# A change to a kernel

A Trainium2 kernel in Tile. Each change is traced through the code before it is run; then its result is given, and at the end why.

## The inputs

From the reference program:

~~~python
D_MODEL = 1024
BATCH = 1
SEQ = 512
DEPTH = 2
HEAD_DIM = 64
CONV_CH = D_MODEL // 4
CONV_WIDTH = 31
ATT_WIDTH = 3 * D_MODEL // 8
N_ATT_HEADS = ATT_WIDTH // HEAD_DIM
DILATION_PAIRS = ((128, 1), (512, 4), (2048, 16))
ATT_BLOCK = 128
ALIBI_MAX_EXP = 8.0
MASK_VALUE = -1e30
REC_WIDTH = 3 * D_MODEL // 8
REC_KEY_DIM = 64
REC_VAL_DIM = 64
N_REC_HEADS = REC_WIDTH // REC_VAL_DIM
REC_KEY_WIDTH = N_REC_HEADS * REC_KEY_DIM
REC_CHUNK = 64
F_TINY = 1e-30
MIX_WIDTH = CONV_CH + ATT_WIDTH + REC_WIDTH
IN_SPLITS = (CONV_CH, CONV_CH, ATT_WIDTH, ATT_WIDTH, ATT_WIDTH,
             REC_KEY_WIDTH, REC_KEY_WIDTH, REC_KEY_WIDTH, REC_WIDTH, REC_WIDTH)
IN_COLS = sum(IN_SPLITS)
D_FF = ((8 * D_MODEL // 3 + 127) // 128) * 128
FFN_CONV_WIDTH = 3
N_MOD = 6
EPS = 1e-6
kernel_name = "hybrid_conv_dilattn_hgrn2_encoder"
_drawn_inputs = setup_inputs
def setup_inputs(seed: int = 0) -> dict:
    key = jax.random.key(seed)
    ks = jax.random.split(key, 18)
    f32 = jnp.float32
    D = D_MODEL
    def nrm(k, shape, scale):
        return jax.random.normal(k, shape, f32) * scale
    return {
        "x": nrm(ks[0], (BATCH, SEQ, D), 1.0),
        "c": nrm(ks[1], (BATCH, D), 1.0),
        "w_ada": nrm(ks[2], (DEPTH, D, N_MOD * D), 0.5 * D ** -0.5),
        "b_ada": nrm(ks[3], (DEPTH, N_MOD * D), 0.02),
        "norm1_w": 1.0 + nrm(ks[4], (DEPTH, D), 0.05),
        "w_in": nrm(ks[5], (DEPTH, D, IN_COLS), D ** -0.5),
        "conv_a_w": nrm(ks[6], (DEPTH, CONV_WIDTH, CONV_CH), CONV_WIDTH ** -0.5),
        "conv_a_b": nrm(ks[7], (DEPTH, CONV_CH), 0.02),
        "ln_a_w": 1.0 + nrm(ks[8], (DEPTH, CONV_CH), 0.05),
        "ln_a_b": nrm(ks[9], (DEPTH, CONV_CH), 0.02),
        "lb_gamma": nrm(ks[10], (DEPTH, 2, REC_KEY_WIDTH), 1.0),
        "rec_norm_w": 1.0 + nrm(ks[11], (DEPTH, REC_WIDTH), 0.05),
        "w_out": nrm(ks[12], (DEPTH, MIX_WIDTH, D), MIX_WIDTH ** -0.5),
        "norm2_w": 1.0 + nrm(ks[13], (DEPTH, D), 0.05),
        "w_up": nrm(ks[14], (DEPTH, D, 2 * D_FF), D ** -0.5),
        "conv_f_w": nrm(ks[15], (DEPTH, FFN_CONV_WIDTH, 2 * D_FF), FFN_CONV_WIDTH ** -0.5),
        "w_down": nrm(ks[16], (DEPTH, D_FF, D), D_FF ** -0.5),
        "final_norm_w": 1.0 + nrm(ks[17], (D,), 0.05),
    }
def setup_inputs(seed=0):
    import zlib
    import numpy as np
    out = dict(_drawn_inputs(seed))
    spreads = {}
    factors = {'norm1_w': 3.777,
     'conv_a_b': 8.0,
     'ln_a_w': 21.875,
     'ln_a_b': 49.546,
     'lb_gamma': 4.865,
     'rec_norm_w': 6.388,
     'norm2_w': 8.0}
    for name, (base, spread) in spreads.items():
        noise = np.random.default_rng([zlib.crc32(name.encode()), seed]).standard_normal(out[name].shape)
        drawn = base * np.exp(spread * noise) if base else spread * noise
        out[name] = __import__('jax').numpy.asarray(drawn.astype(out[name].dtype))
    for name, factor in factors.items():
        out[name] = (out[name] * factor).astype(out[name].dtype)
    return out
~~~

## The kernel

This version passes the check below. Parts that the changes do not touch are left out, as marked.

~~~python
from contextlib import ExitStack
import numpy as np
import concourse.bass as bass
import concourse.tile as tile
from concourse import mybir
from concourse.masks import make_identity
F32 = mybir.dt.float32
F32R = mybir.dt.float32r
U8 = mybir.dt.uint8
AF = mybir.ActivationFunctionType
ALU = mybir.AluOpType
AX = mybir.AxisListType
PSUM = bass.MemoryType.PSUM
L = 2
D = 1024
T = 512
KD = D // 128
NIN = 28
NFF = 22
NH = 6
EPS = 1e-6
TINY = 1e-30
CW = 31
BW = 896
A_VAL, A_GATE, Q_ATT, K_ATT, V_ATT, Q_REC, Z_F, Z_B, I_REC, G_REC = 0, 2, 4, 7, 10, 13, 16, 19, 22, 25
FIRST = [I_REC, A_GATE, Z_F, Z_B, Q_REC, G_REC]
REST = [A_VAL, A_GATE + 1, A_VAL + 1, Q_ATT, K_ATT, V_ATT,
        Z_F + 1, Z_B + 1, Q_REC + 1, I_REC + 1, G_REC + 1, Q_ATT + 1, K_ATT + 1, V_ATT + 1,
        I_REC + 2, G_REC + 2, Q_REC + 2, Z_F + 2, Z_B + 2, Q_ATT + 2, K_ATT + 2, V_ATT + 2]
UPFIRST = 3
GROUPS = [(0, 5), (5, 10), (10, 14), (14, 18), (18, 22)]
OUT1, OUT2 = [5, 2, 6, 3], [0, 1, 4, 7]
H2 = T // 2
BUFFERS = dict(wr=(4, 3), wh=(4, 4), wl=(4, 4), hx=(4, 8), qk=(4, 3), PT=(4, 4), KK=(4, 1), QQ=(4, 1), S=(4, 1),
               TT=(6, 1), ao=(2, 2), vr=(2, 2), va=(2, 1), bias=(4, 2), wa=(4, 1), tmp=(2, 5), P=(2, 2), sc=(1, 1),
               ap=(4.25, 1), acc=(2, 2), sm=(0.03125, 8), km=(2, 1), gs=(2, 3), qr=(2, 2), t2=(2, 2))
ORDER = ["wh", "wl", "wa", "bias", "wr", "tmp", "km", "P", "ap", "acc", "gs", "qr", "vr", "va", "ao", "t2", "sc",
         "hx", "PT", "TT", "qk", "KK", "QQ", "S", "sm"]
MTAG = ["qk", "PT", "KK", "QQ", "S", "TT"]
P_N1, P_BADA, P_CW, P_CB, P_LW, P_LB, P_RW, P_N2, P_FW = 0, 8, 56, 118, 120, 122, 124, 127, 135
P_LAYER = P_FW + 3 * 2 * NFF
P_FINAL = L * P_LAYER
P_GAM = P_FINAL + 8
NPAR = P_GAM + 2 * L * 3
def mix(ap, off, dims):
    return bass.AP(tensor=ap.tensor, offset=ap.offset + off, ap=[ap.ap[0]] + [list(d) for d in dims])
def size(ap):
    n = 1
    for d in ap.shape[1:]:
        n *= d
    return n
def span(ap):
    lo = hi = ap.offset % ap.ap[0][0]
    for s, n in ap.ap[1:]:
        if s > 0:
            hi += s * (n - 1)
        else:
            lo += s * (n - 1)
    return lo, hi
SLACK = 0.5
LAG = 5
ADAF = 0.2
WAR = 0.1
CM = 1.0
CP = 2.5
FINE = 1
WA = 5
SM = 0.2
HK = 8
L0 = 1
BP = 0.5
WM = 4
ADAG = 0.0
ADAH = 0.0
ADAI = 0.0
EV = 0.5
RP = 1.0
AP = 2.0
DM = 1.0
ADAP = 1.0
ADAM = 2.0
BIAS = 0.8
NPE = 5
ADA_ORDER = list(range(16, 24)) + [x for k in range(8) for x in (32 + k, 24 + k)]
ADA_PE = [t for i, t in enumerate(ADA_ORDER) if (i + 1) * NPE // 24 > i * NPE // 24]
class Clock:
    SETS = {AF.Exp: "exp", AF.Sigmoid: "sig", AF.Sqrt: "sqrt", AF.Gelu: "gelu"}
    def __init__(self):
        self.t = dict(PE=0.0, DVE=0.0, ACT=0.0, POOL=0.0)
        self.w = {}
        self.last = {}
        self.avail = {}
        self.psum = set()
        self.set = None
    @staticmethod
    def hop(a, b):
        if a == "PE":
            return 0.0 if b == "PE" else 0.2
        return 0.0 if a == "DMA" else 0.33 if b == "PE" else 0.13
    def written(self, ap, eng=None):
        lo, hi = span(ap)
        return max((t + self.hop(e, eng) for a, b, t, e in self.w.get(ap.tensor.name, ())
                    if a <= hi and lo <= b), default=None)
# ... lines 104 to 119 left out
        ps = any(a.tensor.name in self.psum for a in ins + [out])
# ... lines 121 to 136 left out
    def __init__(self, clock, real, name):
        self.clock, self.real, self.name = clock, real, name
    def __getattr__(self, op):
        f = getattr(self.real, op)
        def call(*a, **k):
            r = f(*a, **k)
            out = k["out"] if "out" in k else a[0]
            aps = [v for v in list(a) + list(k.values()) if isinstance(v, bass.AP)]
            outs = [out] + ([k["accum_out"]] if "accum_out" in k else [])
            ins = [v for v in aps if all(v is not o for o in outs)]
            func = k.get("func", next((v for v in a if isinstance(v, type(AF.Exp))), None))
            self.clock.issue(self.name, self.clock.cost(self.name, op, out, ins, k, func), outs, ins)
            return r
        return call
class Kernel:
    def __init__(self, ctx, tc, a):
        self.tc, self.nc, self.a = tc, tc.nc, a
        nc = self.nc
        self.clk = Clock()
# ... lines 156 to 159 left out
        def pool(name, bufs, **kw):
            return ctx.enter_context(tc.tile_pool(name=name, bufs=bufs, **kw))
        self.one = pool("one", 1)
        self.ps = pool("ps", 1, space=PSUM)
# ... lines 164 to 172 left out
    def place(self):
        for tag in ORDER:
            for o in self.free_slots[tag]:
                self.one.tile([128, o["size"]], F32, tag=o["name"], name=o["name"] + "_0")
    def sb(self, shape, tag, dt=F32):
        q = [o for t in ([tag] if isinstance(tag, str) else tag) for o in self.free_slots[t]]
        o = min(q, key=lambda x: x["last"])
        self.free_slots[o["tag"]].remove(o)
        self.count += 1
        t = o["pool"].tile([128, o["size"]], dt, tag=o["name"], name=f"{o['name']}_{self.count}")
        name = t.tensor.name
        self.slot[name] = o
        if o["pool"] is self.ps:
            self.clk.psum.add(name)
        self.clk.avail[name] = o["last"] + WAR
        n = 1
        for d in shape[1:]:
            n *= d
        v = t[:, :n]
        if len(shape) == 3:
            v = v.rearrange("p (a b) -> p a b", b=shape[2])
        elif len(shape) == 4:
            v = v.rearrange("p (a b c) -> p a b c", b=shape[2], c=shape[3])
        return v
    def pst(self, tag, shape=(128, 512)):
        return self.sb(list(shape), tag)
    def give(self, *tiles):
        for t in tiles:
            o = self.slot.pop(t.tensor.name)
            o["last"] = max(o["last"], self.clk.last.get(t.tensor.name, 0.0))
            self.free_slots[o["tag"]].append(o)
    def room(self, tags, n=1):
        q = [x for tag in ([tags] if isinstance(tags, str) else tags) for x in self.free_slots[tag]]
        if len(q) < n:
            return None
        return sorted(x["last"] for x in q)[n - 1]
    def dma(self, out, in_, eng=None):
        (eng or self.nc.sync).dma_start(out=out, in_=in_)
        c = self.clk
        sb = out if in_.tensor.name in self.a_names else in_
        t = max(c.t.get("DMA", 0.0), c.t["PE"], c.written(sb) or 0.0, c.avail.get(sb.tensor.name, 0.0)) + size(sb) * sb.shape[0] * 4 / 350e3
        c.t["DMA"] = t
        if sb is out:
            lo, hi = span(out)
            c.w.setdefault(out.tensor.name, []).append((lo, hi, t + (4.5 if eng is self.nc.gpsimd else 2.4), "DMA"))
        c.last[sb.tensor.name] = t + 2.0
    def shift(self, out, in_):
        self.nc.sync.dma_start(out=out.bitcast(F32), in_=in_.bitcast(F32))
        c = self.clk
        t = max(c.t.get("DMA", 0.0), c.t["PE"], c.written(in_) or 0.0) + size(in_) * in_.shape[0] * 4 / 350e3
        c.t["DMA"] = t
        lo, hi = span(out)
        c.w.setdefault(out.tensor.name, []).append((lo, hi, t + 2.4, "DMA"))
        c.last[out.tensor.name] = t + 2.4
    def mm(self, out, lhsT, rhs, start, stop, **kw):
        self.nc.tensor.matmul(out, lhsT=lhsT, rhs=rhs, start=start, stop=stop, **kw)
        n, m = size(out), out.shape[0]
        c = 0.009 + n * 0.000408 if rhs.dtype == F32R else n * 0.00168 * {32: 0.5, 64: 0.51}.get(m, 1.0)
        self.clk.issue("PE", c, [out], [lhsT, rhs])
    def transpose(self, out, in_):
        self.nc.tensor.transpose(out, in_, self.ident)
        self.clk.issue("PE", 0.109, [out], [in_])
    def spawn(self, gen, prio, slack=0.0):
        th = dict(gen=gen, prio=prio, need=(), slack=slack)
        self.threads.append(th)
        self.threads.sort(key=lambda x: x["prio"])
        return th
# ... lines 240 to 263 left out
    def advance(self, th):
        try:
            th["need"] = next(th["gen"])
        except StopIteration:
            th["over"] = True
            self.threads.remove(th)
    def run_threads(self):
        now = 0.0
        while self.threads:
            now = max(now, self.clk.t["PE"])
            best = None
            for th in self.threads:
# ... lines 276 to 278 left out
                if r <= now + 0.05:
                    best = (r, th)
                    break
                if best is None or r < best[0]:
                    best = (r, th)
            assert best, "every thread waits"
            now = max(now, best[0])
            self.advance(best[1])
    def queue_chunks(self, chunks, wide):
        self.chunks, self.wide, self.cur_chunk = chunks, wide, 0
        self.raw, self.wt, self.loaded = {}, {}, set()
    def load_chunk(self, i):
        t = self.sb([128, 1024], "wr")
        src = self.chunks[i]
        self.dma(t[:, :src.shape[1]], src)
        self.raw[i] = t[:, :src.shape[1]]
    def loader(self):
        for i in range(len(self.chunks)):
            if i not in self.loaded:
                yield ("wr",)
                self.loaded.add(i)
                self.load_chunk(i)
    def splitter(self):
        for i in range(len(self.chunks)):
            more = MTAG + ["bias", "wa", "ap"] if i in self.wide else []
            yield (lambda: 0.0 if i in self.raw and i <= self.cur_chunk + (WA if i in self.wide else 3) else None,)
            t = self.raw.pop(i)
            yield (t, [["wh"] + more, 1], [["wl"] + more, 1])
            hi = self.sb([128, 1024], ["wh"] + more, F32R)[:, :t.shape[1]]
            self.copy(hi, t)
            yield (hi, DM, [["wl"] + more, 1])
            lo = self.sb([128, 1024], ["wl"] + more, F32R)[:, :t.shape[1]]
            self.v.tensor_tensor(out=lo, in0=t, in1=hi.bitcast(F32), op=ALU.subtract)
            self.give(t)
            self.wt[i] = (hi, lo)
    def next_chunks(self, n=1):
        i = self.cur_chunk
        self.cur_chunk += n
        yield (lambda: 0.0 if all(j in self.wt for j in range(i, i + n)) else None,)
        return [self.wt.pop(j) for j in range(i, i + n)]
    def faster(self, out, in_, act, dve):
        c = self.clk
        w = c.written(in_) or 0.0
        ps = in_.tensor.name in c.psum
        n = size(in_)
        ta = max(c.t["ACT"], w) + 0.000833 * n + (0.05 if ps else 0.093)
        td = max(c.t["DVE"], w) + (0.00104 if ps else 0.00053) * n + 0.07
        (act if ta <= td + BIAS else dve)()
    def scaled(self, out, in_, scale):
        self.faster(out, in_, lambda: self.s.activation(out, in_, AF.Copy, scale=scale),
                    lambda: self.v.tensor_scalar(out, in_, scale, None, ALU.mult))
    def shifted(self, out, in_, bias):
        self.faster(out, in_, lambda: self.s.activation(out, in_, AF.Identity, bias=bias),
                    lambda: self.v.tensor_scalar(out, in_, bias, None, ALU.add))
    def copy(self, out, in_):
        self.faster(out, in_, lambda: self.s.copy(out, in_), lambda: self.v.tensor_copy(out, in_))
    def block(self, ps, w, c0, act, first, last, start=None):
        wh, wl = w
        ah, al = act
        s = slice(c0, c0 + 128)
        wide = size(ps) > H2
# ... lines 340 to 347 left out
    def split_act(self, src, tile2):
        self.copy(tile2[:, 0], src)
        self.v.tensor_tensor(out=tile2[:, 1], in0=src, in1=tile2[:, 0].bitcast(F32), op=ALU.subtract)
    def setup(self):
        nc, one = self.nc, self.one
        def const(name, shape, value):
            t = one.tile(shape, F32, name=name)
            nc.gpsimd.memset(t, value)
            return t
        self.x = [one.tile([128, T], F32, name=f"x{k}") for k in range(KD)]
        self.par = one.tile([128, NPAR], F32, name="par")
        self.cb = one.tile([128, D], F32, name="cb")
        self.msk = one.tile([128, 5, 128], U8, name="msk")
        self.eps = const("eps", [128, 1], EPS)
        self.onesD = const("onesD", [128, 128], 1.0 / D)
        self.mean32 = const("mean32", [128, 1], 1.0 / 32)
        self.onesC = const("onesC", [128, 128], 1.0 / 256)
        self.ident = one.tile([128, 128], F32, name="ident")
        make_identity(nc, self.ident)
        self.dummy = one.tile([128, 1], F32, name="dummy")
        self.st = [const(f"st{d}", [128, 3, 128], 0.0) for d in range(2)]
        self.mod = [one.tile([128, 48], F32, name=f"mod{l}") for l in range(L)]
        self.amul = [one.tile([128, 16], F32, name=f"amul{l}") for l in range(L)]
        self.cT = one.tile([128, 2, KD], F32, name="cT")
        self.lb = one.tile([128, 3, 2, 6], F32, name="lb")
    def bounds(self):
        g = self.par[:, P_GAM:P_GAM + 12].rearrange("p (l j) -> p l j", l=2)
        yield (self.par, lambda: self.clk.written(self.h[KD - 1]))
        lw = self.one.tile([128, 3, 6], F32, name="lw")
        v = self.v
        v.tensor_tensor(out=lw[:, 0], in0=g[:, 0], in1=g[:, 1], op=ALU.max)
        for l in range(2):
            v.tensor_tensor(out=lw[:, 1 + l], in0=g[:, l], in1=lw[:, 0], op=ALU.subtract)
        yield (lw[:, 1:3],)
        self.s.activation(lw[:, 1:3], lw[:, 1:3], AF.Exp)
        yield (lw[:, 1:3],)
        v.tensor_tensor(out=lw[:, 0], in0=lw[:, 1], in1=lw[:, 2], op=ALU.add)
        v.reciprocal(lw[:, 0], lw[:, 0])
        for l in range(2):
            v.tensor_tensor(out=lw[:, 1 + l], in0=lw[:, 1 + l], in1=lw[:, 0], op=ALU.mult)
        v.tensor_tensor(out=lw[:, 2], in0=lw[:, 1], in1=lw[:, 2], op=ALU.add)
        for l in range(2):
            v.tensor_tensor(out=self.lb[:, 0, l], in0=lw[:, 1 + l], in1=lw[:, 1], op=ALU.subtract)
        v.tensor_scalar(self.lb[:, 1], self.lb[:, 0], -1.0, 1.0, ALU.mult, ALU.add)
        v.tensor_scalar(self.lb[:, 2], self.lb[:, 0], -1.0, TINY, ALU.mult, ALU.add)
    def masks(self):
        yield ("PT", lambda: self.clk.written(self.h[KD - 1]))
        t = self.sb([128, 5, 128], "PT")
        self.dma(t, self.a["masks"])
        yield (t,)
        self.copy(self.msk, t)
        self.give(t)
    def pcol(self, l, off, i=0):
        c = l * P_LAYER + off + i
        return self.par[:, c:c + 1]
    def ada_load(self, l, t, tag, eng=None):
        w = self.sb([128, D], tag)
        if l == 0 and t in ADA_PE:
            self.dma(w, self.a["w_sh0"][KD + ADA_PE.index(t)].rearrange("p k c -> p (k c)"), eng)
        else:
            self.dma(w, self.a["w_ada"][l, t], eng)
        return w
    def ada_tile(self, l, t, w):
        self.v.tensor_tensor_reduce(out=w, in0=w, in1=self.cb, scale=1.0, scalar=self.pcol(l, P_BADA, t),
                                    op0=ALU.mult, op1=ALU.add, accum_out=self.mod[l][:, t:t + 1])
        self.ada_mul(l, t)
        self.give(w)
    def ada_pe(self, l, t, w):
        w = w.rearrange("p (k c) -> p k c", c=128)
        ps = self.pst("m")
# ... lines 418 to 422 left out
        u = self.sb([128, 128], "tmp")
# ... lines 424 to 432 left out
    def ada_mul(self, l, t):
        k = t % 8
        if t // 8 in (1, 4):
            j = 0 if t // 8 == 1 else 8
            nw = self.pcol(l, P_N1 if j == 0 else P_N2, k)
            self.v.scalar_tensor_tensor(self.amul[l][:, j + k:j + k + 1], self.mod[l][:, t:t + 1], 1.0, nw,
                                        ALU.add, ALU.mult)
# ... lines 440 to 455 left out
    def sq_acc(self, k, acc, s):
        if k == 0:
            self.s.activation(acc[:, s], self.x[k][:, s], AF.Square)
            return ()
        sq = self.sb([128, T], "tmp")
        self.s.activation(sq[:, s], self.x[k][:, s], AF.Square)
        return (sq,)
    def sq_add(self, sq, acc, s):
        for t in sq:
            self.v.tensor_tensor(out=acc[:, s], in0=acc[:, s], in1=t[:, s], op=ALU.add)
            self.give(t)
    def preload(self, func):
        self.s.activation(self.dummy, self.eps, func)
    def rstd(self, sums, s):
        yield tuple(t[:, s] for t in sums) + ("m2", "tmp", "sm")
        ps = self.pst("m2", [128, 2, 512])
        self.mean_sq(ps[:, 0], sums, s, True, True)
        d = yield from self.roots(ps[:, 0], s)
        yield from self.spread(ps[:, 1], d)
        self.give(d)
        yield (ps[:, 1, :s.stop - s.start],)
        return ps
    def mean_sq(self, ps, sums, s, first, last):
        n = (s.stop - s.start) // 128
        for j, t in enumerate(sums):
            for i in range(n):
                c = s.start + 128 * i
                self.mm(ps[:, i:i + 1], t[:, c:c + 128], self.onesD[:, :1], first and i + j == 0,
                        last and i == n - 1 and j == len(sums) - 1)
    def roots(self, ps, s):
        n = (s.stop - s.start) // 128
        m = self.sb([128, n], "sm")
        yield (ps[:, :n],)
        self.s.activation(m, ps[:, :n], AF.Sqrt, bias=self.eps)
        yield (m,)
        self.v.reciprocal(m, m)
        d = self.sb([128, n, 128], "tmp")
        for i in range(n):
            self.v.tensor_scalar(d[:, i], self.ident, m[:, i:i + 1], float(D), ALU.mult, ALU.mult)
        self.give(m)
        return d
    def spread(self, ps, d):
        for i in range(0, d.shape[1], 2):
            yield (d[:, i:i + 2],)
            self.mm(ps[:, 128 * i:128 * i + 256], self.onesD, d[:, i:i + 2].rearrange("p i t -> p (i t)"), True, True)
    def modulate(self, l, which, k, r, h2, s):
        base = 24 * which
        sh = self.mod[l][:, base + k:base + k + 1]
        am = self.amul[l][:, 8 * which + k:8 * which + k + 1]
        u = self.sb([128, T], "tmp")
        self.v.scalar_tensor_tensor(u[:, s], self.x[k][:, s], am, r, ALU.mult, ALU.mult)
        self.s.activation(h2[:, 0, s], u[:, s], AF.Identity, bias=sh)
        yield
        self.v.scalar_tensor_tensor(h2[:, 1, s], u[:, s], sh, h2[:, 0, s].bitcast(F32), ALU.add, ALU.subtract)
        self.give(u)
        yield
    def out_thread(self, k, r, s):
        o = self.x[k]
        self.v.scalar_tensor_tensor(o[:, s], o[:, s], self.par[:, P_FINAL + k:P_FINAL + k + 1], r,
                                    ALU.mult, ALU.mult)
        self.dma(self.a["out"][:, k, s], o[:, s])
# ... lines 517 to 562 left out
                self.h.append(self.sb([128, 2, T], "hx", F32R))
# ... lines 564 to 603 left out
    def tile_gemm(self, acts, done=()):
        w, = yield from self.next_chunks()
        yield ([self.gtags],)
        ps = self.pst(self.gtags)
        for k, act in enumerate(acts):
            yield (w[0], w[1], act[0], act[1])
            yield from self.block(ps, w, k * 128, act, k == 0, k == len(acts) - 1)
            if done:
                self.give(done[k])
        self.give(*w)
        return ps
    def residual(self, l, off, n, ps, s=slice(0, T)):
        g = self.mod[l][:, off + n:off + n + 1]
        self.v.scalar_tensor_tensor(self.x[n][:, s], ps[:, s], g, self.x[n][:, s], ALU.mult, ALU.add)
        self.give(ps)
    def start(self):
# ... lines 620 to 622 left out
        self.sc, self.sh = {}, {}
        def load_ada(k):
            self.sc[k] = self.ada_load(0, 8 + k, tags)
            self.sh[k] = self.sb([128, KD, 128], tags)
            self.dma(self.sh[k], a["w_sh0"][k])
# ... lines 628 to 636 left out
        self.h = [self.sb([128, 2, T], "hx", F32R) for _ in range(KD)]
        crep = self.sb([128, KD, 32], "sc")
        self.s.activation(self.cT[:, 1], self.cT[:, 0], AF.Sigmoid)
        v.tensor_tensor(out=self.cT[:, 0], in0=self.cT[:, 0], in1=self.cT[:, 1], op=ALU.mult)
        diag = self.sb([128, KD, 128], "TT")
# ... lines 642 to 645 left out
        v.tensor_copy(crep, self.cT[:, 0].unsqueeze(2).to_broadcast([128, KD, 32]))
        def more():
            for k in range(3, KD):
                yield ([tags, 2],)
                load_ada(k)
# ... lines 651 to 656 left out
                sq = self.sb([128, T], "tmp")
# ... lines 658 to 684 left out
        def scales():
            for k in range(KD):
                yield (lambda: 0.0 if k in self.sc else None,)
                yield (self.sc[k], self.cb, SM)
                self.ada_tile(0, 8 + k, self.sc.pop(k))
# ... lines 690 to 710 left out
        def mods():
            for k in range(KD):
                for s in (halves if k < HK else [slice(0, T)]):
                    yield (self.amul[0][:, k:k + 1], self.mod[0][:, k:k + 1], acc[:, s], "tmp", DM)
                    m = self.modulate(0, 0, k, acc[:, s], self.h[k], s)
                    next(m)
                    yield (self.h[k][:, 0, s],)
                    next(m)
            self.give(acc)
# ... lines 720 to 734 left out
        for n, ps in zip(FIRST, pss):
# ... lines 736 to 752 left out
        yield from self.last_group(l, 16, [self.mixed[k] for k in OUT2], (l, 1))
    def finish_mixed(self, k, src):
        yield (lambda: 0.0 if self.open else None,)
        yield ("hx", src)
        t = self.sb([128, 2, T], "hx", F32R)
        self.copy(t[:, 0], src)
        yield (t[:, 0], DM)
        self.v.tensor_tensor(out=t[:, 1], in0=src, in1=t[:, 0].bitcast(F32), op=ALU.subtract)
        self.give(src)
        self.mixed[k] = (t[:, 0], t[:, 1])
    def evac(self, l, n, ps):
        cur, v, sc = self.cur, self.v, self.s
# ... lines 765 to 776 left out
            t = self.sb([128, T], "tmp")
# ... lines 778 to 780 left out
        elif n >= Z_F:
            d, p = (0, n - Z_F) if n < Z_B else (1, n - Z_B)
            yield (ps, "tmp") + (("KK", "TT") if d == 0 else (lambda: 0.0 if ("KK", p) in cur else None,))
            s = self.sb([128, T], "tmp")
            if d == 0:
                cur["KK", p] = self.sb([128, 2, T], "KK")
                cur["TT", p] = self.sb([128, 3, T], "TT")
            KK, TT = cur["KK", p], cur["TT", p]
# ... lines 789 to 799 left out
            self.give(s)
            yield (KK[:, d], DM)
            self.scaled(KK[:, d], KK[:, d], oml)
            if d:
                cur["zb", p] = True
        elif n >= V_ATT:
            p = n - V_ATT
            yield (ps, "tmp")
            t = self.sb([128, T], "tmp")
            self.copy(t, ps)
            self.give(ps)
            cur["Va", p] = self.spawn(self.to_tokens(t, "va"), 0, SLACK)
            yield (lambda: 0.0 if ("qa", p) in cur and ("ka", p) in cur else None,)
            self.spawn(self.att(l, p), AP, SLACK)
        elif n >= Q_ATT:
            q = n < K_ATT
            p = n - Q_ATT if q else n - K_ATT
            own = [slice(0, 64), slice(64, 128)]
            if q:
                yield (ps, "qk")
                t = self.sb([128, 2, T], "qk", F32R)
                for hd in range(2):
                    sc.activation(t[own[hd], hd], ps[own[hd]], AF.Copy, scale=-0.125)
                for hd in range(2):
                    yield (t[:, hd], DM)
                    v.scalar_tensor_tensor(t[own[1 - hd], hd], ps[own[hd]], -0.125, t[own[hd], hd].bitcast(F32),
                                           ALU.mult, ALU.subtract)
            else:
                yield (ps, ["qk", 2])
                t = [self.sb([128, 2, T], "qk", F32R) for _ in range(2)]
                for hd in range(2):
                    self.copy(t[hd][own[hd], 0], ps[own[hd]])
                for hd in range(2):
                    yield (t[hd][:, 0], DM)
                    v.tensor_tensor(out=t[hd][own[hd], 1], in0=ps[own[hd]], in1=t[hd][own[hd], 0].bitcast(F32),
                                    op=ALU.subtract)
            self.give(ps)
            if not q:
                for hd in range(2):
                    yield (t[hd],)
                    self.shift(t[hd][own[1 - hd]], t[hd][own[hd]])
            cur["qa" if q else "ka", p] = t
        elif n >= A_GATE:
            yield (ps, "acc")
            s = self.sb([128, T], "acc")
            sc.activation(s, ps, AF.Sigmoid)
            self.give(ps)
            cur["ag", n - A_GATE] = s
        else:
            if n == 0:
# ... lines 850 to 852 left out
                self.gp.memset(cur["apad"][:, :, T + CW // 2:], 0.0)
            yield (ps, lambda: 0.0 if ("ag", n) in cur and "apad" in cur else None)
            yield (cur["ag", n], DM)
            v.tensor_tensor(out=cur["apad"][:, n, CW // 2:CW // 2 + T], in0=ps, in1=cur["ag", n], op=ALU.mult)
            self.give(ps)
# ... lines 858 to 861 left out
    def to_tokens(self, t, tag):
        yield (t, "m", tag)
        pt = self.pst("m", [128, 4, 128])
        for c in range(4):
            self.transpose(pt[:, c], t[:, c * 128:(c + 1) * 128])
        self.give(t)
        o = self.sb([128, 4, 128], tag)
        self.cur[tag] = o
        yield (pt,)
        self.copy(o, pt)
        self.give(pt)
    def conv(self, l, n):
# ... lines 874 to 896 left out
        sq = [self.sb([128, T], "tmp") for _ in range(2)]
# ... lines 898 to 910 left out
        for i in range(2):
            yield (0.3, "tmp")
            lw, lb = self.pcol(l, P_LW, i), self.pcol(l, P_LB, i)
            v.tensor_tensor(out=acc[i], in0=acc[i], in1=r, op=ALU.mult)
            v.tensor_scalar(acc[i], acc[i], lw, lb, ALU.mult, ALU.add)
            s = self.sb([128, T], "tmp")
            self.s.activation(s, acc[i], AF.Sigmoid)
# ... lines 918 to 921 left out
    def rec(self, l, p):
        cur = self.cur
        v, mm = self.v, self.mm
        KK, TT, q = cur.pop(("KK", p)), cur.pop(("TT", p)), cur.pop(("q", p))
        yield (cur.pop(("V", p)), "QQ", "km", "S", "sc")
        V = cur["vr"]
        QQ = self.sb([128, 2, T], "QQ")
        kd = self.sb([128, T], "km")
        v.tensor_tensor(out=kd, in0=KK[:, 0], in1=KK[:, 1], op=ALU.add)
        for d in range(2):
            v.tensor_tensor(out=QQ[:, d], in0=q, in1=TT[:, 1 - d], op=ALU.mult)
        S = self.sb([128, 2, 4, 128], "S")
        sc = self.sb([128, 2, 4, 32], "sc")
        def scores(lhs, rhs, w):
            ps = self.pst("m2", [128, 2, 512])
            for c in range(4):
                for hd in range(2):
                    for j in range(4):
                        mm(ps[32 * j:32 * j + 32, hd, c * w:(c + 1) * w], lhs(hd, c * 128 + 32 * j),
                           rhs(hd, c * 128 + 32 * j), True, True, tile_position=(64 * hd, 32 * j))
            return ps[:, :, :4 * w].rearrange("p h (c w) -> p h c w", c=4)
        hp = lambda t, hd: t[64 * hd:64 * hd + 64]
        yield (kd, q, "m2")
        ps = scores(lambda hd, s: hp(kd, hd)[:, s:s + 32], lambda hd, s: hp(q, hd)[:, s:s + 32], 32)
        self.give(kd, q)
        h = 1
        diag = True
        for lev in range(7):
            n = T // (2 * h)
# ... lines 951 to 1003 left out
        for d in range(2):
            cs = range(3) if d == 0 else range(1, 4)
            yield (KK, "m", "tmp")
            kt_ps = self.pst("m", [128, 4, 128])
            for c in cs:
                self.transpose(kt_ps[:, c], KK[:, d, c * 128:(c + 1) * 128])
            kt = self.sb([128, 4, 128], "tmp")
            self.copy(kt[:, cs[0]:cs[-1] + 1], kt_ps[:, cs[0]:cs[-1] + 1])
            self.give(kt_ps)
            kts.append(kt)
        self.give(KK)
        for d in range(2):
            cs = range(3) if d == 0 else range(1, 4)
            kt = kts[d]
            yield (kt, "m")
            u = self.pst("m", [128, 4, 128])
            for c in cs:
                mm(u[:, c], kt[:, c], V[:, c], True, True)
            self.give(kt)
            yield (u,)
            st = self.st[d]
            seq = list(cs) if d == 0 else list(cs)[::-1]
            for i, c in enumerate(seq):
                for hd in range(2):
                    r = slice(64 * hd, 64 * hd + 64)
                    if i == 0:
                        v.tensor_copy(st[r, i, r], u[r, c, r])
                    else:
                        v.scalar_tensor_tensor(st[r, i, r], st[r, i - 1, r], TT[r, d, 128 * c:128 * c + 1], u[r, c, r],
                                               ALU.mult, ALU.add)
            self.give(u)
        self.give(TT)
        yield (self.st[0], self.st[1], S, "m")
        o = self.pst("m", [128, 4, 128])
        for c in range(4):
            for hd in range(2):
                mm(o[:, c, 64 * hd:64 * hd + 64], S[:, hd, c], V[:, c, 64 * hd:64 * hd + 64],
                   c == 0 and hd == 0, False)
            last = [x for x in ((1, c - 1) if c > 0 else None, (0, 2 - c) if c < 3 else None) if x]
            for i, (qi, si) in enumerate(last):
                mm(o[:, c], QQ[:, qi, c * 128:(c + 1) * 128], self.st[1 - qi][:, si],
                   False, c == 3 and i == len(last) - 1)
        self.give(S, QQ, V)
        yield (o, ["tmp", 2], "sm")
        sq = self.sb([128, 8, 64], "tmp")
        ov = o.rearrange("p c (h e) -> p (c h) e", h=2)
        self.s.activation(sq, ov, AF.Square)
        rs = self.sb([128, 8], "sm")
        on = self.sb([128, 8, 64], "tmp")
        yield (sq,)
        v.tensor_reduce(rs, sq, AX.X, ALU.add)
        self.give(sq)
        self.s.activation(rs, rs, AF.Sqrt, bias=self.eps, scale=1.0 / 64)
        yield (rs,)
        v.reciprocal(rs, rs)
        v.tensor_tensor(out=on, in0=ov, in1=rs.unsqueeze(2).to_broadcast([128, 8, 64]), op=ALU.mult)
        self.give(o, rs)
        yield (on, "m")
# ... lines 1062 to 1070 left out
    def att(self, l, p):
# ... lines 1072 to 1075 left out
        for hd in range(2):
            self.dma(bias[hd], self.a["bias"][2 * p + hd])
        PT = [self.sb([128, 2, T], "PT") for _ in range(4)]
        ths = []
        for hd in range(2):
# ... lines 1081 to 1085 left out
        V = cur["va"]
        yield tuple(PT) + (V, "m")
        o = self.pst("m")
        for kt in range(4):
# ... lines 1090 to 1102 left out
    def att_tile(self, q, k, b, PT, hd, qt):
        v, mm = self.v, self.mm
# ... lines 1105 to 1110 left out
        P = self.sb([128, T], "P")
# ... lines 1112 to 1117 left out
        self.s.activation(P, P, AF.Exp, scale=-1.0, bias=mn, accum_out=z)
# ... lines 1119 to 1124 left out
        for kt in range(4):
# ... lines 1126 to 1131 left out
    def ffn(self, l):
        self.gtags = ["g", "m", "m2"]
        if l + 1 < L:
            self.ada2 = self.spawn(self.ada_thread(l, range(40, 48), ["bias", "wa"], ADAF, ADAH), 4)
            order = [x for k in range(8) for x in (8 + k, k)] + list(range(16, 24)) \
                + [x for k in range(8) for x in (32 + k, 24 + k)] + list(range(40, 48))
            self.ada = self.spawn(self.ada_thread(l + 1, order, ["bias", "wa"], ADAF, ADAG), 5)
        self.m, self.gate = {}, {}
        pss = yield from self.first_group(2 * UPFIRST)
        acts = [(h[:, 0], h[:, 1]) for h in self.h]
        for j in range(UPFIRST):
            for i in range(2):
                self.spawn(self.ffn_col(l, j, i, pss[2 * j + i]), 3 if j == 0 else 4)
        for gi, (j0, j1) in enumerate(GROUPS):
            for j in range(j0, j1):
                if j >= UPFIRST:
                    for i in range(2):
                        self.spawn(self.ffn_col(l, j, i, (yield from self.tile_gemm(acts))), 3)
                if j == j0 and 0 < gi < len(GROUPS) - 1:
                    yield from self.down(l, gi - 1)
        self.give(*self.h)
        yield from self.down(l, len(GROUPS) - 2)
        if l + 1 < L:
            yield (self.ada,)
        j0, j1 = GROUPS[-1]
        yield (lambda: 0.0 if all(j in self.m for j in range(j0, j1)) else None,)
        yield from self.last_group(l, 40, [self.m[j] for j in range(j0, j1)], (l + 1, 0) if l + 1 < L else None)
    def down(self, l, gi):
        yield (self.ada2,)
        j0, j1 = GROUPS[gi]
        yield (lambda: 0.0 if all(j in self.m for j in range(j0, j1)) else None,)
        for n in range(KD):
            ps = yield from self.tile_gemm([self.m[j] for j in range(j0, j1)])
            self.residual(l, 40, n, ps)
        self.give(*[self.m[j][0] for j in range(j0, j1)])
    def ffn_col(self, l, j, i, ps):
# ... lines 1168 to 1170 left out
        t = self.sb([128, T], "tmp")
        self.s.activation(t, ps, AF.Copy, scale=w[1])
# ... lines 1173 to 1183 left out
        g = self.gate.pop(j)
        yield (g, t, [MTAG, 1], DM)
        v.tensor_tensor(out=t, in0=g, in1=t, op=ALU.mult)
        self.give(g)
        m = self.sb([128, 2, T], MTAG, F32R)
        yield (t,)
        self.copy(m[:, 0], t)
        yield (m[:, 0], DM)
        v.tensor_tensor(out=m[:, 1], in0=t, in1=m[:, 0].bitcast(F32), op=ALU.subtract)
        self.give(t)
        self.m[j] = (m[:, 0], m[:, 1])
    def main(self):
        for l in range(L):
            yield from self.mixers(l)
            yield from self.ffn(l)
    def run(self):
        a = self.a
        ch, wide = [], set()
        for l in range(L):
            wide |= set(range(len(ch), len(ch) + KD))
            ch += [a["w_in0"][l, k] for k in range(KD)] + [a["w_in"][l, n] for n in range(len(REST))]
            ch += [a["w_out1"][l, n] for n in range(KD)] + [a["w_out2"][l, k] for k in range(len(OUT2))]
            wide |= set(range(len(ch) - len(OUT2), len(ch) + KD))
            ch += [a["w_up0"][l, k] for k in range(KD)]
            up = lambda j: [a["w_up"][l, 2 * (j - UPFIRST) + i] for i in range(2)]
            dn = lambda gi: [a["w_down1"][l, n, :, GROUPS[gi][0] * 128:GROUPS[gi][1] * 128] for n in range(KD)]
            for gi, (j0, j1) in enumerate(GROUPS):
                for j in range(j0, j1):
                    if j >= UPFIRST:
                        ch += up(j)
                    if j == j0 and 0 < gi < len(GROUPS) - 1:
                        ch += dn(gi - 1)
            ch += dn(len(GROUPS) - 2) + [a["w_down2"][l, k] for k in range(GROUPS[-1][1] - GROUPS[-1][0])]
            wide |= set(range(len(ch) - GROUPS[-1][1] + GROUPS[-1][0], len(ch)))
        self.queue_chunks(ch, wide)
        with self.tc.manual_schedule():
            self.setup()
            self.spawn(self.main(), 9)
            self.run_threads()
def layout(x, c, w_ada, b_ada, norm1_w, w_in, conv_a_w, conv_a_b, ln_a_w, ln_a_b, lb_gamma, rec_norm_w,
           w_out, norm2_w, w_up, conv_f_w, w_down, final_norm_w):
    g = {k: np.asarray(v) for k, v in locals().items()}
    out = {}
    out["xT"] = g["x"][0].T.reshape(KD, 128, T).transpose(1, 0, 2)
    out["c"] = g["c"].reshape(1, D)
    out["cT"] = g["c"].reshape(KD, 128).T
    out["w_sh0"] = g["w_ada"][0].reshape(KD, 128, 48, 128).transpose(2, 1, 0, 3)[[*range(KD), *ADA_PE]]
    out["w_ada"] = g["w_ada"].transpose(0, 2, 1).reshape(L, 48, 128, D)
    def tiles(w):
        l, k, n = w.shape
        return w.reshape(l, k // 128, 128, n // 128, 128).transpose(0, 3, 2, 1, 4).reshape(l, n // 128, 128, k)
    wi = g["w_in"].reshape(L, KD, 128, NIN, 128)
    out["w_in0"] = wi[:, :, :, FIRST].reshape(L, KD, 128, len(FIRST) * 128)
    out["w_in"] = tiles(g["w_in"])[:, REST]
    wo = g["w_out"].reshape(L, KD, 128, D)
    out["w_out1"] = tiles(wo[:, OUT1].reshape(L, len(OUT1) * 128, D))
    out["w_out2"] = wo[:, OUT2]
    pairs = [t for j in range(NFF) for t in (j, NFF + j)]
    wu = g["w_up"].reshape(L, KD, 128, 2 * NFF, 128)
    out["w_up0"] = wu[:, :, :, pairs[:2 * UPFIRST]].reshape(L, KD, 128, 2 * UPFIRST * 128)
    out["w_up"] = tiles(g["w_up"])[:, pairs[2 * UPFIRST:]]
    j0 = GROUPS[-1][0]
    out["w_down1"] = tiles(g["w_down"][:, :j0 * 128])
    out["w_down2"] = g["w_down"][:, j0 * 128:].reshape(L, NFF - j0, 128, D)
    def cols(v):
        return v.reshape(-1, 128).T
    par = []
    for l in range(L):
        par += [cols(g["norm1_w"][l]), cols(g["b_ada"][l])]
        par += [g["conv_a_w"][l].reshape(CW, 2, 128).transpose(2, 1, 0).reshape(128, 2 * CW)]
        par += [cols(g[k][l]) for k in ("conv_a_b", "ln_a_w", "ln_a_b", "rec_norm_w", "norm2_w")]
        par += [g["conv_f_w"][l].reshape(3, 2 * NFF, 128).transpose(2, 1, 0).reshape(128, 6 * NFF)]
    par += [cols(g["final_norm_w"]), cols(g["lb_gamma"])]
    out["par"] = np.concatenate(par, axis=1)
    assert out["par"].shape[1] == NPAR
    s, t = np.arange(128)[:, None] % 32, np.arange(128)[None, :] % 32
    out["masks"] = np.stack([(s // (2 * h) == t // (2 * h)) & (s // h != t // h) for h in (1, 2, 4, 8, 16)],
                            1).astype(np.float32)
    d = np.abs(np.arange(BW)[None, :] - 384 - np.arange(128)[:, None])
    m = (d <= 64).astype(np.float64) + ((d % 4 == 0) & (d <= 256)) + (d % 16 == 0)
    slope = 2.0 ** (-8.0 * np.arange(1, NH + 1) / NH)
    out["bias"] = np.where(m > 0, slope[:, None, None].astype(np.float32) * d - np.log(np.maximum(m, 1)),
                           1e30).astype(np.float32)
    return {k: np.ascontiguousarray(v) for k, v in out.items()}
def build(tc, aps):
    with ExitStack() as ctx:
        Kernel(ctx, tc, aps).run()
def kernel(**inputs):
    import concourse.bacc as bacc
    from concourse.bass_utils import run_bass_kernel_spmd
    arrays = layout(**inputs)
    nc = bacc.Bacc("TRN2", target_bir_lowering=False, num_devices=1, dynamic_dma_scratch_size=1024)
    aps = {k: nc.dram_tensor(k, v.shape, mybir.dt.from_np(v.dtype), kind="ExternalInput").ap()
           for k, v in arrays.items()}
    aps["out"] = nc.dram_tensor("out", (128, KD, T), F32, kind="ExternalOutput").ap()
    with tile.TileContext(nc) as tc:
        build(tc, aps)
    r = run_bass_kernel_spmd(nc, [arrays], core_ids=[0])
# ... lines 1282 to 1284 left out
~~~

## The check

Each version is built for the chip and then run in the instruction-level simulator with its race detector on. The run must end, and the outputs must be finite and agree with the reference within bounds. A version can fail by a data race, a semaphore race, a deadlock, NaN or inf, wrong values, a read of memory that it has not written, or a refusal by the build. The simulator fills memory that was never written with NaN and refuses most reads of bytes that still belong to an earlier tile. Tile gives a tile its slot at its first write; tiles of one tag take their slots in the order in which the code first writes them, while other ready work may be reordered; a deadlock over slots is found when the kernel is built.

## Change 1, to the kernel above

~~~diff
--- before.py
+++ after.py
@@ -31,7 +31,7 @@
 GROUPS = [(0, 5), (5, 10), (10, 14), (14, 18), (18, 22)]
 OUT1, OUT2 = [5, 2, 6, 3], [0, 1, 4, 7]
 H2 = T // 2
-BUFFERS = dict(wr=(4, 3), wh=(4, 4), wl=(4, 4), hx=(4, 8), qk=(4, 3), PT=(4, 4), KK=(4, 1), QQ=(4, 1), S=(4, 1),
+BUFFERS = dict(wr=(4, 5), wh=(4, 4), wl=(4, 4), hx=(4, 8), qk=(4, 3), PT=(4, 4), KK=(4, 1), QQ=(4, 1), S=(4, 1),
                TT=(6, 1), ao=(2, 2), vr=(2, 2), va=(2, 1), bias=(4, 2), wa=(4, 1), tmp=(2, 5), P=(2, 2), sc=(1, 1),
                ap=(4.25, 1), acc=(2, 2), sm=(0.03125, 8), km=(2, 1), gs=(2, 3), qr=(2, 2), t2=(2, 2))
 ORDER = ["wh", "wl", "wa", "bias", "wr", "tmp", "km", "P", "ap", "acc", "gs", "qr", "vr", "va", "ao", "t2", "sc",
@@ -216,6 +216,15 @@
             lo, hi = span(out)
             c.w.setdefault(out.tensor.name, []).append((lo, hi, t + (4.5 if eng is self.nc.gpsimd else 2.4), "DMA"))
         c.last[sb.tensor.name] = t + 2.0
+    def add_dma(self, out, in_):
+        self.nc.gpsimd.dma_start(out=out.bitcast(F32), in_=in_, accum_op=ALU.add)
+        c = self.clk
+        t = max(c.t.get("ADD", 0.0), c.t["PE"], c.written(out) or 0.0) + size(in_) * in_.shape[0] * 4 / 200e3
+        c.t["ADD"] = t
+        lo, hi = span(out)
+        l = c.w.setdefault(out.tensor.name, [])
+        l[:] = [e for e in l if not (lo <= e[0] and e[1] <= hi)] + [(lo, hi, t + 3.0, "DMA")]
+        c.last[in_.tensor.name] = c.last[out.tensor.name] = t + 3.0
     def shift(self, out, in_):
         self.nc.sync.dma_start(out=out.bitcast(F32), in_=in_.bitcast(F32))
         c = self.clk
@@ -284,8 +293,8 @@
             assert best, "every thread waits"
             now = max(now, best[0])
             self.advance(best[1])
-    def queue_chunks(self, chunks, wide):
-        self.chunks, self.wide, self.cur_chunk = chunks, wide, 0
+    def queue_chunks(self, chunks, wide, by_dma):
+        self.chunks, self.wide, self.by_dma, self.cur_chunk = chunks, wide, by_dma, 0
         self.raw, self.wt, self.loaded = {}, {}, set()
     def load_chunk(self, i):
         t = self.sb([128, 1024], "wr")
@@ -306,9 +315,14 @@
             yield (t, [["wh"] + more, 1], [["wl"] + more, 1])
             hi = self.sb([128, 1024], ["wh"] + more, F32R)[:, :t.shape[1]]
             self.copy(hi, t)
-            yield (hi, DM, [["wl"] + more, 1])
+            yield (hi, [["wl"] + more, 1]) + (() if i in self.by_dma else (DM,))
             lo = self.sb([128, 1024], ["wl"] + more, F32R)[:, :t.shape[1]]
-            self.v.tensor_tensor(out=lo, in0=t, in1=hi.bitcast(F32), op=ALU.subtract)
+            if i in self.by_dma:
+                self.s.activation(lo, hi.bitcast(F32), AF.Copy, scale=-1.0)
+                yield (lo,)
+                self.add_dma(lo, t)
+            else:
+                self.v.tensor_tensor(out=lo, in0=t, in1=hi.bitcast(F32), op=ALU.subtract)
             self.give(t)
             self.wt[i] = (hi, lo)
     def next_chunks(self, n=1):
@@ -365,7 +379,7 @@
         self.ident = one.tile([128, 128], F32, name="ident")
         make_identity(nc, self.ident)
         self.dummy = one.tile([128, 1], F32, name="dummy")
-        self.st = [const(f"st{d}", [128, 3, 128], 0.0) for d in range(2)]
+        self.st = [one.tile([128, 3, 64], F32, name=f"st{d}") for d in range(2)]
         self.mod = [one.tile([128, 48], F32, name=f"mod{l}") for l in range(L)]
         self.amul = [one.tile([128, 16], F32, name=f"amul{l}") for l in range(L)]
         self.cT = one.tile([128, 2, KD], F32, name="cT")
@@ -816,28 +830,28 @@
             p = n - Q_ATT if q else n - K_ATT
             own = [slice(0, 64), slice(64, 128)]
             if q:
-                yield (ps, "qk")
+                yield (ps, "qk", "tmp")
                 t = self.sb([128, 2, T], "qk", F32R)
+                lo = self.sb([128, T], "tmp", F32R)
+                sc.activation(t, ps.unsqueeze(1).to_broadcast([128, 2, T]), AF.Copy, scale=-0.125)
+                yield (t[:, 0], DM)
+                v.scalar_tensor_tensor(lo, ps, -0.125, t[:, 0].bitcast(F32), ALU.mult, ALU.subtract)
+                self.give(ps)
+                yield (lo,)
                 for hd in range(2):
-                    sc.activation(t[own[hd], hd], ps[own[hd]], AF.Copy, scale=-0.125)
-                for hd in range(2):
-                    yield (t[:, hd], DM)
-                    v.scalar_tensor_tensor(t[own[1 - hd], hd], ps[own[hd]], -0.125, t[own[hd], hd].bitcast(F32),
-                                           ALU.mult, ALU.subtract)
+                    self.shift(t[own[1 - hd], hd], lo[own[hd]])
+                self.give(lo)
             else:
                 yield (ps, ["qk", 2])
                 t = [self.sb([128, 2, T], "qk", F32R) for _ in range(2)]
+                self.copy(t[0][:, 0], ps)
+                yield (t[0][:, 0], DM)
+                v.tensor_tensor(out=t[0][:, 1], in0=ps, in1=t[0][:, 0].bitcast(F32), op=ALU.subtract)
+                self.give(ps)
+                yield (t[0],)
                 for hd in range(2):
-                    self.copy(t[hd][own[hd], 0], ps[own[hd]])
-                for hd in range(2):
-                    yield (t[hd][:, 0], DM)
-                    v.tensor_tensor(out=t[hd][own[hd], 1], in0=ps[own[hd]], in1=t[hd][own[hd], 0].bitcast(F32),
-                                    op=ALU.subtract)
-            self.give(ps)
-            if not q:
-                for hd in range(2):
-                    yield (t[hd],)
-                    self.shift(t[hd][own[1 - hd]], t[hd][own[hd]])
+                    self.shift(t[1][own[hd]], t[0][own[1]])
+                self.shift(t[0][own[1]], t[0][own[0]])
             cur["qa" if q else "ka", p] = t
         elif n >= A_GATE:
             yield (ps, "acc")
@@ -928,8 +942,7 @@
         QQ = self.sb([128, 2, T], "QQ")
         kd = self.sb([128, T], "km")
         v.tensor_tensor(out=kd, in0=KK[:, 0], in1=KK[:, 1], op=ALU.add)
-        for d in range(2):
-            v.tensor_tensor(out=QQ[:, d], in0=q, in1=TT[:, 1 - d], op=ALU.mult)
+        v.tensor_tensor(out=QQ, in0=q.unsqueeze(1).to_broadcast([128, 2, T]), in1=TT[:, 1:], op=ALU.mult)
         S = self.sb([128, 2, 4, 128], "S")
         sc = self.sb([128, 2, 4, 32], "sc")
         def scores(lhs, rhs, w):
@@ -1018,19 +1031,19 @@
             yield (kt, "m")
             u = self.pst("m", [128, 4, 128])
             for c in cs:
-                mm(u[:, c], kt[:, c], V[:, c], True, True)
+                for hd in range(2):
+                    r = slice(64 * hd, 64 * hd + 64)
+                    mm(u[r, c, :64], kt[:, c, r], V[:, c, r], True, True, tile_position=(0, 64 * hd))
             self.give(kt)
             yield (u,)
             st = self.st[d]
             seq = list(cs) if d == 0 else list(cs)[::-1]
             for i, c in enumerate(seq):
-                for hd in range(2):
-                    r = slice(64 * hd, 64 * hd + 64)
-                    if i == 0:
-                        v.tensor_copy(st[r, i, r], u[r, c, r])
-                    else:
-                        v.scalar_tensor_tensor(st[r, i, r], st[r, i - 1, r], TT[r, d, 128 * c:128 * c + 1], u[r, c, r],
-                                               ALU.mult, ALU.add)
+                if i == 0:
+                    v.tensor_copy(st[:, i], u[:, c, :64])
+                else:
+                    v.scalar_tensor_tensor(st[:, i], st[:, i - 1], TT[:, d, 128 * c:128 * c + 1], u[:, c, :64],
+                                           ALU.mult, ALU.add)
             self.give(u)
         self.give(TT)
         yield (self.st[0], self.st[1], S, "m")
@@ -1041,8 +1054,10 @@
                    c == 0 and hd == 0, False)
             last = [x for x in ((1, c - 1) if c > 0 else None, (0, 2 - c) if c < 3 else None) if x]
             for i, (qi, si) in enumerate(last):
-                mm(o[:, c], QQ[:, qi, c * 128:(c + 1) * 128], self.st[1 - qi][:, si],
-                   False, c == 3 and i == len(last) - 1)
+                for hd in range(2):
+                    r = slice(64 * hd, 64 * hd + 64)
+                    mm(o[:, c, r], QQ[r, qi, c * 128:(c + 1) * 128], self.st[1 - qi][r, si],
+                       False, c == 3 and hd == 1 and i == len(last) - 1, tile_position=(64 * hd, 0))
         self.give(S, QQ, V)
         yield (o, ["tmp", 2], "sm")
         sq = self.sb([128, 8, 64], "tmp")
@@ -1198,10 +1213,11 @@
             yield from self.ffn(l)
     def run(self):
         a = self.a
-        ch, wide = [], set()
+        ch, wide, by_dma = [], set(), set()
         for l in range(L):
             wide |= set(range(len(ch), len(ch) + KD))
             ch += [a["w_in0"][l, k] for k in range(KD)] + [a["w_in"][l, n] for n in range(len(REST))]
+            by_dma |= set(range(len(ch) - len(REST), len(ch) + KD))
             ch += [a["w_out1"][l, n] for n in range(KD)] + [a["w_out2"][l, k] for k in range(len(OUT2))]
             wide |= set(range(len(ch) - len(OUT2), len(ch) + KD))
             ch += [a["w_up0"][l, k] for k in range(KD)]
@@ -1215,7 +1231,7 @@
                         ch += dn(gi - 1)
             ch += dn(len(GROUPS) - 2) + [a["w_down2"][l, k] for k in range(GROUPS[-1][1] - GROUPS[-1][0])]
             wide |= set(range(len(ch) - GROUPS[-1][1] + GROUPS[-1][0], len(ch)))
-        self.queue_chunks(ch, wide)
+        self.queue_chunks(ch, wide, by_dma)
         with self.tc.manual_schedule():
             self.setup()
             self.spawn(self.main(), 9)
@@ -1272,7 +1288,7 @@
     import concourse.bacc as bacc
     from concourse.bass_utils import run_bass_kernel_spmd
     arrays = layout(**inputs)
-    nc = bacc.Bacc("TRN2", target_bir_lowering=False, num_devices=1, dynamic_dma_scratch_size=1024)
+    nc = bacc.Bacc("TRN2", target_bir_lowering=False, num_devices=1, dynamic_dma_scratch_size=4096)
     aps = {k: nc.dram_tensor(k, v.shape, mybir.dt.from_np(v.dtype), kind="ExternalInput").ap()
            for k, v in arrays.items()}
     aps["out"] = nc.dram_tensor("out", (128, KD, T), F32, kind="ExternalOutput").ap()
~~~

### Trace

1. The hunks, in order.
- `BUFFERS`: `wr` goes from (4, 3) to (4, 5). SBUF space.
- New `add_dma`: GpSimd DMA with `accum_op=ALU.add` into `out.bitcast(F32)`.
- `queue_chunks`: takes `by_dma`.
- `splitter`: for chunks in `by_dma`, `lo` is written by a ScalarE Copy with scale -1, then `add_dma(lo, t)`. Tags `wr`, `wh`, `wl`.
- `setup`: `st` becomes [128, 3, 64] with no memset.
- `evac`, q and k branches: full-width operations, a new `tmp` tile, `shift` DMAs. Tags `qk`, `tmp`.
- `rec`: `QQ` in one instruction from `TT[:, 1:]`.
- `rec`: `u` per head with column tiles, `st` updated over 128 partitions. PSUM tag `m`.
- `rec`: state matmuls into `o` per head with `tile_position=(64 * hd, 0)`.
- `run`: builds `by_dma`.
- `dynamic_dma_scratch_size` goes from 1024 to 4096.

2. Space. Does SBUF still hold everything? The first number is KiB per partition: `wr` tiles are [128, 1024] fp32, 4 KiB.
- Old 4 KiB slots: wr 3, wh 4, wl 4, hx 8, qk 3, PT 4, KK 1, QQ 1, S 1, bias 2, wa 1 make 32 slots, 131072 B.
- TT: 6144 B.
- 2 KiB slots: ao 2, vr 2, va 1, tmp 5, P 2, acc 2, km 1, gs 3, qr 2, t2 2 make 22 slots, 45056 B.
- sc 1024, ap 4352, sm 256. Old `BUFFERS` total: 187904 B. New: 187904 + 8192 = 196096 B.
- `setup`: x 16384; par has P_LAYER = 135 + 132 = 267, NPAR = 534 + 8 + 12 = 554, 2216 B; cb 4096; msk 640; onesD, onesC, ident 1536; eps, mean32, dummy padded 96; st now 2 × 768 = 1536 (was 3072); mod 384; amul 128; cT 64; lb 144; and in `bounds` lw 72. Sum 27296 B, with small padding about 27350 B.
- New total about 223450 B, plus scratch 4096, about 227550 B. The Trainium skill, "SBUF — State Buffer", gives 224 KiB active, 229376 B. The printed tiles leave about 1800 B.
- `__init__` and `start` are partly left out and may allocate more. The space fits on the printed lines, narrowly.

3. `by_dma` indices. Layer 0: `ch` holds 8 + 22 = 30 entries, so the range is 8..37: the 22 `w_in` chunks and the 8 `w_out1` chunks. `wide` holds 0..7 and then starts at 38, so the two sets are disjoint.

4. Split by DMA. `lo = -hi` is written as F32R, and `hi` is already rounded, so the negation is exact. The DMA adds `t`, giving `t - hi`. The Trainium skill, "DMA: Bandwidth & Descriptors", allows accumulation only from GpSimd, and the line uses `nc.gpsimd`. Both sides are F32 by the bitcast and name each element once. It warns that another access beside an accumulate is lost. The activation writes `lo` under the same tile name, so the DMA is ordered after it. The later matmul reads wait on the DMA as writer. The next `wr` load into the slot of `t` is a new tile of the same tag and waits for the release of `t`. `lo` is now unrounded fp32 read as F32R, a residue of tiny size. Whether the build objects to this is not shown.

5. q branch. The activation writes both planes of `t` with hi on all 128 partitions, a read of PSUM with step 0. `lo = -0.125*ps - hi` has one PSUM input and one SBUF input, both starting at partition 0. For hd 0, `t[64:128, 0] <- lo[0:64]`. For hd 1, `t[0:64, 1] <- lo[64:128]`. Plane 0 is hi over lo of head 0, and plane 1 is lo over hi of head 1, as before. The shift overwrites `t[64:128, 0]`, which the VectorE instruction reads. The DMA needs `lo`, the output of that instruction, so it comes after.

6. k branch. `t[0]` gets hi and lo of both heads. Both halves of `t[1]` get `t[0][64:128]`, which is head 1. Then `t[0][64:128] <- t[0][0:64]`. Can the third DMA overwrite before the first two have read? The answer need not rest on queue order. The write-after-read dependency is tracked on tile `t[0]`, so a wait is generated. `t[1]` is fully written. Contents match the old layout.

7. `QQ`. Old: plane 0 is q·TT[1], plane 1 is q·TT[0]. New: `TT[:, 1:]` gives plane 0 = q·TT[1], plane 1 = q·TT[2]. Is plane 2 equal to plane 0 at this point? The writers of `TT` are in lines 789 to 799, left out. A [128, 3, T] shape admits a duplicated plane, but that is not printed. The question stays open: either an equal copy, wrong values, or an unwritten read.

8. `u` and `st`. For d 0, c runs 0, 1, 2. For each, hd 0 writes `u[0:64, c, :64]` and hd 1 writes `u[64:128, c, :64]` with column position 64, matching the start partition. K is 128, so both share one row group. Each has start and stop, with nothing accumulated. These equal the old diagonal blocks. `st[:, 0..2]` is written in full for both d (seq 0,1,2 and 3,2,1). The readers use si = c-1 in 0..2 and 2-c in 2..0. The memset is no longer needed, because every byte read is written.

9. Accumulation bits in `o`. `o` is 512 fp32 columns, one bank. Only c 0, hd 0 sets start, over 128 partitions. Each S matmul overwrites its 64 columns, and the state matmuls then add. The arithmetic is unchanged.

10. Row tiles in `o`. For c 0, `last = [(0, 2)]`. hd 0 reads partitions 0:64 with position (0, 0) and writes columns 0:64. hd 1 follows at once, reads partitions 64:128 with position (64, 0) and writes columns 64:128. Both write all four quadrants of the same bank. For c 1 and 2 the pairs alternate four times, and c 3 has one pair. Does anything order them? They touch disjoint columns and sit adjacent on TensorE, where two instructions get queue order only. The Trainium skill, "PSUM — Partial Sum Buffer", states that different row tiles may not access one bank at the same time and that software must synchronise them. It measured the collision error at 4 or more fp32 columns, and here there are 64. The passing `scores` keeps row tiles apart: `ps[..., hd, ...]` in a [128, 2, 512] tile gives each `hd` its own bank. The new lines have no such separation and no wait. This is a PSUM bank conflict on the first call of `rec`.

11. Ranking. Space (step 2) would stop the build first, but the printed sum fits by about 1.8 KiB. The `TT[:, 2]` read (step 7) comes earlier in `rec` than the conflict. It stops the run only if unwritten, which rests on unseen lines, and a wrong value would show only at the end. The conflict of step 10 is certain from the printed lines. The forecast is a data race, the PSUM bank conflict between the two row tiles writing `o`.

Verdict before the run: it fails with a data race (chance of passing: 17 in 100).

### Result

The version failed with a data race.

~~~text
PsumBankConflict: PSUM bank conflict (core 0): PE WRITE(m_3_218_1609) and the earlier PE WRITE(m_3_218_1609) both use PSUM bank 7, partitions 0-31, and nothing orders them: the earlier instruction is PE instruction #870 and engine PE is only synchronized with PE instructions through #850. PSUM collision: two Tensor Engine matmuls from different row tiles (stationary operands at SBUF partitions 0 and 64, tiling mode 64x128) write the same PSUM bank quadrant (partitions 0-127 and 0-127) without ordering. The PE array runs different row tiles of one tiling mode concurrently; on trn2 this is NRT error 1004 (PSUM_COLLISION) at 4 or more fp32 columns per matmul and silently wrong sums at 1-2 columns.
Prior Instruction I-1612 :  PE Matmult wait:S[DVE_49]>=171 out=[dt.float32@m_3_218_1609_set:[[512, 128], [1, 64]]] in=[dt.float32@st1_156_set+128:[[192, 64], [1, 64]], dt.float32@QQ0_134_925_set:[[1024, 64], [1, 128]]] start_tensor_calc=False stop_tensor_calc=False tile_size=(64, 128) tile_position=(0, 0) 
Current Instruction I-1613 :  PE Matmult out=[dt.float32@m_3_218_1609_set+64:[[512, 128], [1, 64]]] in=[dt.float32@st1_156_set+12416:[[192, 64], [1, 64]], dt.float32@QQ0_134_925_set+65536:[[1024, 64], [1, 128]]] start_tensor_calc=False stop_tensor_calc=False tile_size=(64, 128) tile_position=(64, 0) 
~~~

## Trying a fix

Step 10 found this fault. I-1612 at tile_position (0, 0) and I-1613 at (64, 0) are its `hd` 0 and `hd` 1 for c 0, PE #870 and after, both in m_3_218_1609, bank 7. Each head's row tile needs its own bank.

~~~diff
--- before.py
+++ after.py
@@ -1047,21 +1047,20 @@
             self.give(u)
         self.give(TT)
-        yield (self.st[0], self.st[1], S, "m")
-        o = self.pst("m", [128, 4, 128])
+        yield (self.st[0], self.st[1], S, ["m", 2])
+        o = [self.pst("m", [128, 4, 64]) for _ in range(2)]
         for c in range(4):
             for hd in range(2):
-                mm(o[:, c, 64 * hd:64 * hd + 64], S[:, hd, c], V[:, c, 64 * hd:64 * hd + 64],
-                   c == 0 and hd == 0, False)
+                mm(o[hd][:, c], S[:, hd, c], V[:, c, 64 * hd:64 * hd + 64], c == 0, False)
             last = [x for x in ((1, c - 1) if c > 0 else None, (0, 2 - c) if c < 3 else None) if x]
             for i, (qi, si) in enumerate(last):
                 for hd in range(2):
                     r = slice(64 * hd, 64 * hd + 64)
-                    mm(o[:, c, r], QQ[r, qi, c * 128:(c + 1) * 128], self.st[1 - qi][r, si],
-                       False, c == 3 and hd == 1 and i == len(last) - 1, tile_position=(64 * hd, 0))
+                    mm(o[hd][:, c], QQ[r, qi, c * 128:(c + 1) * 128], self.st[1 - qi][r, si],
+                       False, c == 3 and i == len(last) - 1, tile_position=(64 * hd, 0))
         self.give(S, QQ, V)
-        yield (o, ["tmp", 2], "sm")
+        yield tuple(o) + (["tmp", 2], "sm")
         sq = self.sb([128, 8, 64], "tmp")
-        ov = o.rearrange("p c (h e) -> p (c h) e", h=2)
-        self.s.activation(sq, ov, AF.Square)
+        for hd in range(2):
+            self.s.activation(sq[:, 4 * hd:4 * hd + 4], o[hd], AF.Square)
         rs = self.sb([128, 8], "sm")
         on = self.sb([128, 8, 64], "tmp")
@@ -1072,6 +1071,8 @@
         yield (rs,)
         v.reciprocal(rs, rs)
-        v.tensor_tensor(out=on, in0=ov, in1=rs.unsqueeze(2).to_broadcast([128, 8, 64]), op=ALU.mult)
-        self.give(o, rs)
+        for hd in range(2):
+            v.tensor_tensor(out=on.rearrange("p (c h) e -> p c h e", h=2)[:, :, hd], in0=o[hd],
+                            in1=rs[:, 4 * hd:4 * hd + 4].unsqueeze(2).to_broadcast([128, 4, 64]), op=ALU.mult)
+        self.give(*o, rs)
         yield (on, "m")
         oT = self.pst("m")
~~~

Each bank now sees one row tile. Its first S matmul sets start, clearing only that head's bits, and `on` keeps its (c h) order. The new cost is two `m` slots at once, which left-out holders could make unobtainable. The message names m_3, so there are likely four. `TT[:, 1:]` in step 7 and the accumulate DMAs could still hide wrong values or another race; passing is moderately likely. Chance of passing: 66 in 100.

The patched version passed the check.

The run confirms that one `m` bank per head removes the conflict and that the values hold; the patched version was not run on a chip. The patch cures the fault and keeps the [128, 3, 64] `st` and the row tiles. It gives up one more `m` slot per call of `rec`, and the Square and the multiply into `on` become two instructions each. Each bank also takes the full-height `S` matmuls, so what it sees alone is one 64-row tile, not one row tile in all; the check found no conflict between those two kinds of write. That two slots would come free was a guess at left-out holders, which the run bears out.

## Why change 1 failed

The deciding rule is the one that step 10 takes from the PSUM page: two TensorE writes from different row tiles of one tiling mode into one bank and quadrant collide unless software orders them. Queue order is not enough. On trn2 the collision is a hardware error at this width of 64 columns, as step 10 and the message say; this version was not run on a chip. Before the change, one matmul over all 128 partitions of the zeroed, block-diagonal `st` served both heads, so there was a single row tile.

The trace in hindsight. Step 10 decided it, naming the c 0 pair that the message reports. Step 8 is wrong to speak of one row group: with K of 128 each `u` matmul takes all four, as one row tile. Its conclusion stands.

Step 7 rested on left-out writers of `TT`. The patched version keeps `TT[:, 1:]`, so that read was no second fault in the simulator. Step 2 rested on partly left-out `__init__` and `start`: the build fitted. Step 4's doubt about the build and step 6's wait before the third `shift` are settled for the checker, since those lines stand in the patched version.

To carry over. When matmuls have different row values in `tile_position`, check which PSUM bank and quadrants each one writes. Disjoint columns and queue order do not protect two row tiles of one tiling mode in one bank and quadrant; separate banks or a wait do.
